# A change to a kernel

A Trainium2 kernel in raw Bass. Each change is traced through the code before it is run; then its result is given, and at the end why.

## The inputs

From the reference program:

~~~python
D_MODEL = 2048
BATCH = 1
SEQ = 256
DEPTH = 2
N_MIXERS = 2
PLE_DIM = 256
CONV_K = 31
FFN_CONV_K = 3
D_FF = 5632
DIFF_HEAD_DIM = 128
DIFF_HEADS = D_MODEL // (2 * DIFF_HEAD_DIM)
Q_BLOCK = 128
N_CONV_LAYERS = (DEPTH + 1) // 2
N_ATTN_LAYERS = DEPTH // 2
RMS_EPS = 1e-6
LN_EPS = 1e-5
MASK_VALUE = -1e30
kernel_name = "hybrid_conformer_conv_diff_attn_convffn"
_drawn_inputs = setup_inputs
def setup_inputs(seed: int = 0) -> dict:
    key = jax.random.key(seed)
    ks = jax.random.split(key, 32)
    D, F, dh = D_MODEL, D_FF, DIFF_HEAD_DIM
    na, nb = N_CONV_LAYERS, N_ATTN_LAYERS
    nrm = lambda k, shape, s: jax.random.normal(k, shape, jnp.float32) * s
    gain = lambda k, shape: 1.0 + 0.05 * jax.random.normal(k, shape, jnp.float32)
    return {
        "x": nrm(ks[0], (BATCH, SEQ, D), 1.0),
        "p": nrm(ks[1], (DEPTH, BATCH, SEQ, PLE_DIM), 1.0),
        "pre_mix_g": gain(ks[2], (DEPTH, D)),
        "post_mix_g": gain(ks[3], (DEPTH, D)),
        "conv_w_pw1": nrm(ks[4], (na, D, 2 * D), D ** -0.5),
        "conv_b_pw1": nrm(ks[5], (na, 2 * D), 0.02),
        "conv_w_dw": nrm(ks[6], (na, CONV_K, D), CONV_K ** -0.5),
        "conv_b_dw": nrm(ks[7], (na, D), 0.02),
        "conv_ln_g": gain(ks[8], (na, D)),
        "conv_ln_b": nrm(ks[9], (na, D), 0.02),
        "conv_w_pw2": nrm(ks[10], (na, D, D), D ** -0.5),
        "conv_b_pw2": nrm(ks[11], (na, D), 0.02),
        "attn_w_qkv": nrm(ks[12], (nb, D, 3 * D), D ** -0.5),
        "attn_lambda_q1": nrm(ks[13], (nb, dh), 0.1),
        "attn_lambda_k1": nrm(ks[14], (nb, dh), 0.1),
        "attn_lambda_q2": nrm(ks[15], (nb, dh), 0.1),
        "attn_lambda_k2": nrm(ks[16], (nb, dh), 0.1),
        "attn_subln_g": gain(ks[17], (nb, 2 * dh)),
        "attn_w_o": nrm(ks[18], (nb, D, D), D ** -0.5),
        "pre_ffn_g": gain(ks[19], (DEPTH, D)),
        "post_ffn_g": gain(ks[20], (DEPTH, D)),
        "ffn_w_in": nrm(ks[21], (DEPTH, D, 2 * F), D ** -0.5),
        "ffn_w_dw": nrm(ks[22], (DEPTH, FFN_CONV_K, 2 * F), FFN_CONV_K ** -0.5),
        "ffn_w_out": nrm(ks[23], (DEPTH, F, D), F ** -0.5),
        "ple_pre_g": gain(ks[24], (DEPTH, D)),
        "ple_w_gate": nrm(ks[25], (DEPTH, D, D), D ** -0.5),
        "ple_b_gate": nrm(ks[26], (DEPTH, D), 0.02),
        "ple_w_proj": nrm(ks[27], (DEPTH, PLE_DIM, D), PLE_DIM ** -0.5),
        "ple_post_g": gain(ks[28], (DEPTH, D)),
    }
def setup_inputs(seed=0):
    import zlib
    import numpy as np
    out = dict(_drawn_inputs(seed))
    spreads = {}
    factors = {'attn_lambda_q1': 64.0,
     'attn_lambda_k1': 54.752,
     'attn_subln_g': 2.691,
     'ple_pre_g': 4.48,
     'ple_b_gate': 24.143,
     'attn_lambda_q2': 6.281,
     'attn_lambda_k2': 6.853}
    for name, (base, spread) in spreads.items():
        noise = np.random.default_rng([zlib.crc32(name.encode()), seed]).standard_normal(out[name].shape)
        drawn = base * np.exp(spread * noise) if base else spread * noise
        out[name] = __import__('jax').numpy.asarray(drawn.astype(out[name].dtype))
    for name, factor in factors.items():
        out[name] = (out[name] * factor).astype(out[name].dtype)
    return out
~~~

## The kernel

This version passes the check below. Parts that the changes do not touch are left out, as marked.

~~~python
import math
from contextlib import ExitStack
import concourse.bass as bass
from concourse import mybir
F32 = mybir.dt.float32
F32R = mybir.dt.float32r
ALU = mybir.AluOpType
ACT = mybir.ActivationFunctionType
AX_X = mybir.AxisListType.X
P = 128
RING = 4
UNIT_KT = 2
UNIT_N = 512
PAIR_N = UNIT_N // 2
# ... lines 15 to 17 left out
class Tally:
    def __init__(self, sem):
        self.sem, self.n, self.loop = sem, 0, None
# ... lines 21 to 23 left out
    def value(self):
        return self.n if self.loop is None else self.loop[0] * self.loop[1] + self.n
# ... lines 26 to 33 left out
def trunk(nc, t, out):
    D = t["x"].shape[2]
    T = t["x"].shape[1]
    FF = t["ffn_w_out"].shape[1]
    DEPTH = t["p"].shape[0]
    PLE = t["p"].shape[3]
# ... lines 40 to 43 left out
    KT = D // P
    FT = FF // P
    HALVES = T // P
    NC = D // UNIT_N
    UPC = KT // UNIT_KT
    FUPC = FT // UNIT_KT
    PIECES = NC * HALVES
# ... lines 51 to 53 left out
    CH_GLU, CH_FFN, CH_QK = D // PAIR_N, FF // PAIR_N, D // PAIR_N
    ACT_PAIRS = 5
    PE_TAPS = 14
    WARM_UP, WARM = 6, 5
    GRING = 12
# ... lines 59 to 68 stand in the diff
        UNITS += units
    made_before, chunks = {}, 0
    for name in place:
# ... lines 72 to 78 stand in the diff
    HNORM = {"mix0": 0, "ffn0": 1, "ple0": 2, "mix1": 3, "ffn1": 4, "ple1": 5}
    BLOCKS, PV_LAG = HEADS * HALVES, 6
# ... lines 81 to 86 left out
    arena = -(-nc.sbuf_base // 32) * 32
    SLOT = 4096
    top = [arena + 4 * FT * 2 * T]
    nbytes = lambda shape: 4 * math.prod(shape[1:])
# ... lines 91 to 95 left out
    x_at = top[0]
# ... lines 97 to 101 left out
    ident = sb("ident", [P, P])
    ones = sb("ones", [P, P])
    p_rows = sb("p_rows", [P, HALVES, PLE])
    p_x = sb("p_x", [P, PLE // P, 2, T], F32R)
    stat = sb("stat", [P, HALVES, NC])
    hstat = sb("hstat", [P, HALVES, NC])
# ... lines 108 to 130 left out
    for layer in range(DEPTH):
# ... lines 132 to 142 left out
    def tenant(at, name, shape, dt=F32):
        assert at % 32 == 0
        return nc.alloc_sbuf_tensor_at(name, shape, dt, offset=at)
# ... lines 146 to 169 left out
    y_kept = tenant(x_at + nbytes([P, KT, T]), "y_kept", [P, PIECES, UNIT_N])
    x32 = tenant(x_at, "x32", [P, KT, T])
    xn = tenant(x_at + nbytes([P, KT, T]), "xn", [P, KT, T])
# ... lines 173 to 178 stand in the diff
    qk = tenant(arena, "qk", [P, HEADS, 4, T])
    v_sb = tenant(arena + 8 * SLOT, "v_sb", [P, HALVES, D])
    w_t = tenant(arena + 12 * SLOT, "w_t", [P, HEADS, 3, P])
    lam_rows = tenant(arena + 12 * SLOT, "lam_rows", [P, 4, P])
    score = tenant(arena + 15 * SLOT, "score", [P, 2, 2, T])
# ... lines 184 to 190 stand in the diff
            return ctx.enter_context(nc.semaphore(name))
        ps = ctx.enter_context(nc.psum_tensor("ps", [P, 8, UNIT_N], F32))
        tiles = ps[:].rearrange("p b (k t) -> p (b k) t", t=T)
# ... lines 194 to 197 left out
        units_used = sem("units_used")
        set_free = sem("set_free")
        consts_landed = {name: sem(f"consts_landed_{name}") for name in ("first", "second", "pool")}
        x_landed = [sem(f"x_landed{c}") for c in range(NC)]
        p_landed = sem("p_landed")
# ... lines 203 to 209 left out
        hstats_done = sem("hstats_done")
        var_ready = sem("var_ready")
        rstd_ready = sem("rstd_ready")
# ... lines 213 to 216 left out
        rstd_all_ready = sem("rstd_all_ready")
        p_turned = sem("p_turned")
        p_hi = sem("p_hi")
        p_ready = sem("p_ready")
        stats_done = sem("stats_done")
        h_updated = sem("h_updated")
# ... lines 223 to 228 stand in the diff
        x32_ready = sem("x32_ready")
        xn_ready = sem("xn_ready")
        glu_scaled = sem("glu_scaled")
        glu_done = sem("glu_done")
# ... lines 233 to 255 left out
        mid_hi = sem("mid_hi")
        mid_ready = sem("mid_ready")
# ... lines 258 to 263 stand in the diff
        sig_done = sem("sig_done")
# ... lines 265 to 276 left out
        lam_exps = sem("lam_exps")
# ... lines 278 to 284 stand in the diff
        def used(u):
            return u + RING
# ... lines 287 to 295 left out
        def wait_chunk(engine, name, c, half, units):
# ... lines 297 to 306 left out
        def glu_slot(u):
            return SLOT_OF[u % GRING]
# ... lines 309 to 324 left out
        def _(sp):
# ... lines 326 to 329 left out
            def token_stage(name, w, units, chunks_per_loop=1):
                wv = w.rearrange("(k p) n -> p k n", p=P)
                with sp.Fori(0, w.shape[1] // (UNIT_N * chunks_per_loop)) as i:
                    for n in range(chunks_per_loop * units):
                        cc, j = divmod(n, units)
                        u = place[name] + n
                        columns = bass.ds(i * (chunks_per_loop * UNIT_N) + cc * UNIT_N, UNIT_N)
                        load(i, chunks_per_loop * units, u,
                             [(raw[:, u % RING, q], wv[:, UNIT_KT * j + q, columns]) for q in range(UNIT_KT)])
            def feature_stage(name, w, blocks, chunks):
                wv = w.rearrange("(k p) (b n) -> p k b n", p=P, b=blocks)
# ... lines 341 to 347 left out
            def projection(layer, name, chunks):
                wv = t["ple_w_proj"][layer].rearrange("(k p) n -> p k n", p=P)
                for c in chunks:
# ... lines 351 to 356 stand in the diff
                if u >= GRING:
                    sp.wait_ge(glu_used, u - GRING + 1)
                for b in range(2):
                    sp.dma_start(wg[:, glu_slot(u), :, PAIR_N * b:PAIR_N * (b + 1)],
                                 wv[:, UNIT_KT * j:UNIT_KT * (j + 1), b, PAIR_N * c:PAIR_N * (c + 1)]).then_inc(glu_landed[glu_slot(u)], 16)
            rows = t["x"][0].rearrange("(h p) n -> p h n", p=P)
            def load_x(c):
                for n in range(2):
# ... lines 365 to 375 stand in the diff
                    sp.wait_ge(glu_used, max(n for n in range(CH_GLU * UPC) if glu_slot(n) == u) + 1)
                load(None, 0, u, [(raw[:, u % RING, q], wv[:, UNIT_KT * u + q, 0:UNIT_N]) for q in range(UNIT_KT)])
# ... lines 378 to 382 left out
            for layer in range(DEPTH):
# ... lines 384 to 391 left out
                wv = t["ple_w_gate"][layer].rearrange("(k p) n -> p k n", p=P)
# ... lines 393 to 397 left out
            for n in range(PIECES):
                c, half, columns = piece(n)
                sp.wait_ge(h_updated, PIECES * ADD["ple1"] + n + 1)
                sp.dma_start(rows[:, half, columns], h[:, half, columns]).then_inc(out_stored, 16)
            sp.wait_ge(out_stored, 16 * PIECES)
        @block.gpsimd
        def _(pool):
            nc.gpsimd.memset(ident[:], 0.0).then_inc(pool_consts, 1)
# ... lines 406 to 411 left out
            nc.gpsimd.memset(inv_d[:], 1.0 / D).then_inc(pool_consts, 1)
            load_constants(pool, "second")
# ... lines 414 to 419 stand in the diff
                pool.wait_ge(var_ready, powers[0])
                nc.gpsimd.tensor_tensor(dst, src, minus_half[:, 0:n], ALU.pow).then_inc(rstd_ready, 1)
# ... lines 422 to 424 left out
                pool.dma_start(bias[:], src.partition_broadcast(P)).then_inc(bias_landed, 16)
# ... lines 426 to 441 stand in the diff
                    pool.wait_ge(h_updated, PIECES * (ADD["ple0"] + 1))
# ... lines 443 to 452 left out
                if layer == 0:
                    pool.wait_ge(p_turned, 1)
                    pool.dma_start(p_rows[:], rows_of_p(1)).then_inc(p_landed, 16)
# ... lines 456 to 465 stand in the diff
                power(rstd[:], meansq[:], HALVES)
                power(rstd[:], meansq[:], HALVES)
        @block.scalar
        def _(act):
            act.sem_inc(stats_done, 1)
            act.sem_inc(hstats_done, 1)
            def split(i, per, first, n):
                for u in range(first, first + n):
                    act.wait_ge(landed[u % RING], plus(i, 32 * per // RING, 32 * (u // RING + 1)))
                    act.wait_ge(units_used, plus(i, per, slot_free(u)))
                    nc.scalar.copy(w_hi[:, u % RING], raw[:, u % RING]).then_inc(hi_split, 1)
# ... lines 477 to 483 left out
            def h_squares(norm, add=None, pieces=range(PIECES)):
                for n in pieces:
                    c, half, columns = piece(n)
                    if add is None:
                        act.wait_ge(x_landed[c], 32)
                    else:
                        act.wait_ge(h_updated, PIECES * ADD[add] + n + 1)
                    act.wait_ge(hstats_done, PIECES * HNORM[norm] + n + 1)
                    nc.scalar.activation(h_sink[:], h[:, half, columns], ACT.Square,
                                         accum_out=hstat[:, half, c:c + 1]).then_inc(hstats_done, 1)
            def x_high(left, scale, kts=range(KT)):
                for kt in kts:
                    if kt % 4 == 0:
                        act.wait_ge(turned, PIECES * (LEFT[left] - 1) + kt // 2 + 2)
                    nc.scalar.activation(x[:, kt, 0], tiles[:, turned_at(left, kt)], ACT.Copy, scale=scale(kt)).then_inc(x_hi, 1)
# ... lines 499 to 511 left out
            def new_h_behind(add, left, scale, first, project):
# ... lines 513 to 526 left out
            def keep_rstd(n, bank=6):
                act.wait_ge(spread, n)
                nc.scalar.copy(rstd_all[:], ps[:, bank, 0:T]).then_inc(rstd_all_ready, 1)
            def keep_columns(some):
                for g in some:
# ... lines 532 to 535 left out
                    nc.scalar.copy(dst[:, first:first + rows], ps[:, bank, at:at + rows]).then_inc(cols_ready, 1)
            keep_columns(range(1))
            h_squares("mix0", pieces=range(PIECES - HALVES))
            keep_columns(range(1, 2))
# ... lines 540 to 545 stand in the diff
                if c:
# ... lines 547 to 578 left out
            for p in range(PAIRS):
                gate_of(p)
                first_taps(p)
                if p == 2:
                    square(0)
                    square(1)
# ... lines 585 to 590 stand in the diff
                if 3 <= p < PAIRS - 1:
                    square(p - 1)
                if p == PAIRS - 3:
                    act.wait_ge(glu_used, CH_GLU * UPC - 2 * UPC + 6)
# ... lines 595 to 597 left out
            act.wait_ge(glu_used, CH_GLU * UPC)
            split(None, 0, 1, RING - 1)
            for g in range(KT // 2):
                act.wait_ge(scaled, g + 1)
                for kt in range(2 * g, 2 * g + 2):
# ... lines 603 to 608 stand in the diff
            def token_stage(name, add, biases=False, done=0):
                def post(i, c):
                    end = place[name] + UPC * (c + 1 if i is None else 1 + peeled)
                    def made(half):
                        if biases:
                            act.wait_ge(biased, c * HALVES + (half + 1))
                        else:
                            wait_chunk(act, name, c, half, plus(i, UPC, used(end)))
                    y_squares(c * HALVES + PIECES * ADD[add], lambda half: ps[:, c * HALVES + half], c, made)
                peeled = int(done > 0)
                if done:
# ... lines 620 to 625 stand in the diff
                    def project_early(c):
                        act.wait_ge(units_used, used(place["early1"] + c + 1))
                        nc.scalar.copy(z_early[:, :, UNIT_N * c:UNIT_N * (c + 1)],
                                       ps[:, 4 + 2 * c:6 + 2 * c]).then_inc(early_ready, 1)
                    new_h_behind("ple0", "mix1", lambda kt: col("pre_mix_g", KT + kt), place["qk"], project_early)
                    def qk_chunk(i, c, s, last):
# ... lines 632 to 638 left out
                        act.wait_ge(units_used, plus(i, per, used(first + UPC)))
                        nc.scalar.copy(qk[:, c], ps[:, 4 * s:4 * s + 4, T:2 * T]).then_inc(low_copied, 1)
# ... lines 641 to 660 left out
                    def copy_weights(b):
                        act.wait_ge(wts_turned, b + 1)
                        blocks = slice(0, 1) if b % 2 == 0 else slice(1, 3)
# ... lines 664 to 697 left out
                    token_stage("wo", "mix1", done=2)
                new_h(f"mix{layer}", f"ffn{layer}", lambda kt: col("pre_ffn_g", layer * KT + kt), place[f"up{layer}"])
# ... lines 700 to 708 stand in the diff
                        split(i, per, first + UPC + RING + k, 1)
                    split(i, per, first + 2 * RING, RING)
                    act.wait_ge(units_used, plus(i, per, used(first + UPC)))
                    act.wait_ge(mid_ready, c + (layer * CH_FFN + 1))
                    nc.scalar.copy(ext[:, :, FK - 1:], ps[:, 4 * s:4 * s + 4, T:2 * T]).then_inc(low_copied, 1)
# ... lines 714 to 720 left out
                    act.wait_ge(taps_done, c + (layer * CH_FFN + 1))
# ... lines 722 to 729 left out
                def down_chunk(i, c, cc, last):
                    per, first = 2 * FUPC, place[f"down{layer}"] + FUPC * (c if i is None else cc)
                    split(i, per, first + 2 * RING, FUPC - RING - 1)
                    y_squares(c * HALVES + PIECES * ADD[f"ffn{layer}"], lambda half: ps[:, c * HALVES + half], c,
                              lambda half: wait_chunk(act, f"down{layer}", c, half, plus(i, per, used(first + FUPC))))
# ... lines 735 to 744 left out
                def squares(c):
                    y_squares(c * HALVES + PIECES * ADD[f"ple{layer}"],
                              lambda half: z[:, half, bass.ds(c * UNIT_N, UNIT_N)], c,
# ... lines 748 to 776 stand in the diff
                        squares(c)
                    chunk(i, UPC, place[f"gates{layer}"] + (0 if i is not None else UPC * (c - 1)), post, tail)
# ... lines 779 to 788 left out
        def _(dve):
# ... lines 790 to 793 left out
            stats = [0]
            def split(i, per, first, n):
                for u in range(first, first + n):
                    dve.wait_ge(hi_split, plus(i, per, u + 1))
                    dve.wait_ge(units_used, plus(i, per, slot_free(u)))
                    nc.vector.tensor_tensor(w_lo[:, u % RING], raw[:, u % RING], w_hi[:, u % RING].bitcast(F32),
                                            ALU.subtract).then_inc(split_done, 1)
# ... lines 801 to 807 left out
            def inverse_root(partial, count):
                stats[0] += 1
                step.mark(nc.vector.tensor_reduce(ssum[:], partial[:], AX_X, ALU.add))
                dve.wait_ge(dve_step, step.value())
                nc.vector.tensor_scalar(meansq[:], ssum[:], 1.0 / count, RMS_EPS, ALU.mult, ALU.add).then_inc(var_ready, 1)
            def x_low(left, scale, kts=range(KT)):
                for kt in kts:
                    if kt % 2 == 0:
                        dve.wait_ge(x_hi, KT * LEFT[left] + kt + 2)
                    nc.vector.scalar_tensor_tensor(x[:, kt, 1], tiles[:, turned_at(left, kt)], scale(kt), x[:, kt, 0].bitcast(F32),
                                                   ALU.mult, ALU.subtract).then_inc(x_ready, 1)
# ... lines 819 to 828 left out
            def residual(source, pieces):
                for n in pieces:
                    c, half, columns = piece(n)
                    nc.vector.scalar_tensor_tensor(h[:, half, columns], source(c, half), rstd[:, half:half + 1],
                                                   h[:, half, columns], ALU.mult, ALU.add).then_inc(h_updated, 1)
# ... lines 834 to 846 left out
            def new_h_behind(source, left, scale, first):
# ... lines 848 to 1021 left out
            low_of(5)
# ... lines 1023 to 1028 stand in the diff
                    dve.wait_ge(bias_landed, 16)
                def post(i, c):
                    bank = lambda half: ps[:, c * HALVES + half]
                    if biases:
                        end = place[name] + UPC * (1 + int(done > 0) if i is not None else c + 1)
                        add_bias(c, lambda half: wait_chunk(dve, name, c, half, plus(i, UPC, used(end))), bank, bank)
# ... lines 1035 to 1045 left out
            for layer in range(DEPTH):
                if layer == 1:
# ... lines 1048 to 1112 left out
                    def head_norm(c):
                        dve.wait_ge(rstd_ready, stats[0])
                        dve.wait_ge(o_copied, BPC * (c + 1))
                        for half in range(HALVES):
                            part = hn[:, half, UNIT_N * c:UNIT_N * (c + 1)].rearrange("p (a e) -> p a e", e=2 * DH)
# ... lines 1118 to 1124 stand in the diff
                        if 1 <= a <= BLOCKS:
                            weights(a - 1)
# ... lines 1127 to 1151 left out
                def p_low(layer):
                    dve.wait_ge(p_hi, layer + 1)
# ... lines 1154 to 1160 stand in the diff
                    def ahead(k):
                        split(i, per, first + UPC + RING + k, 1)
# ... lines 1163 to 1173 left out
                    dve.wait_ge(dve_step, step.value())
# ... lines 1175 to 1194 left out
                def down_chunk(i, c, cc, last):
                    per, first = 2 * FUPC, place[f"down{layer}"] + FUPC * (c if i is None else cc)
                    split(i, per, first + 2 * RING, FUPC - RING - 1)
                    dve.wait_ge(gain_landed, 16 * (ADD[f"ffn{layer}"] + 1))
# ... lines 1199 to 1207 left out
                left, first = f"ple{layer}", place[f"gate{layer}"]
# ... lines 1209 to 1233 stand in the diff
                            wait_chunk(dve, f"gate{layer}", 0, half, used(place[f"gate{layer}"] + UPC))
                        else:
                            end = place[f"gates{layer}"] + UPC * (c if i is None else 1)
                            wait_chunk(dve, f"gates{layer}", c - 1, half, plus(i, UPC, used(end)))
                    if i is not None or c:
                        dve.wait_ge(z_done, c * HALVES + PIECES * layer)
                    if i is None and not c:
                        dve.wait_ge(bias_landed, 16 * (layer + 2))
                        dve.wait_ge(gain_landed, 16 * (ADD[f"ple{layer}"] + 1))
# ... lines 1243 to 1250 stand in the diff
                        nc.vector.tensor_tensor(part, part, sig[:, half], ALU.mult).then_inc(z_done, 1)
                    times_gain(c * HALVES + PIECES * ADD[f"ple{layer}"], c,
# ... lines 1253 to 1268 left out
        def _(pe):
            pe.sem_inc(units_used, RING)
            mm = nc.tensor.matmul
# ... lines 1272 to 1278 left out
            def turn_h(add, chunks):
                left = {"ffn0": "ple0", "ffn1": "ple1"}.get(add)
                for c in chunks:
                    for n in range(4 * HALVES):
                        half, kt = (0, n) if n < 4 else (1, n - 4)
                        kt += 4 * c
                        if n == 0:
                            pe.wait_ge(h_updated, PIECES * ADD[add] + HALVES * c + 1)
                        if n == 2:
                            pe.wait_ge(h_updated, PIECES * ADD[add] + HALVES * (c + 1))
                        ins = nc.tensor.transpose(tiles[:, turned_at(left, kt), P * half:P * (half + 1)], h[:, half, P * kt:P * (kt + 1)], ident[:])
                    ins.then_inc(turned, HALVES)
# ... lines 1291 to 1327 left out
            def token_unit(u, bank, kts, operand, start, stop, between=lambda: None):
# ... lines 1329 to 1340 left out
            def token_chunk(i, first, bank, left=None, between=lambda j: None, start_with=4):
                for j in range(UPC):
                    u = first + j
                    if left is not None:
                        pe.wait_ge(x_ready, KT * LEFT[left] + max(2 * j + 2, start_with))
                    pe.wait_ge(split_done, plus(i, UPC, is_split(u)))
                    token_unit(u, bank, (2 * j, 2 * j + 1), x, j == 0, j == UPC - 1)
                    between(j)
            def token_stage(name, left, start_with=4):
                with pe.Fori(0, NC) as i:
                    token_chunk(i, place[name], lambda half: ps[:, i * HALVES + half], left, start_with=start_with)
# ... lines 1352 to 1357 left out
            def turn_x(c):
# ... lines 1359 to 1361 left out
                for kt in range(4 * c, 4 * c + 4):
                    for half in range(HALVES):
                        ins = nc.tensor.transpose(tiles[:, KT // 2 + kt % (KT // 2), P * half:P * (half + 1)],
                                                  h[:, half, P * kt:P * (kt + 1)], ident[:])
                    if kt % 2 == 1:
# ... lines 1367 to 1373 stand in the diff
                        ins = mm(ps[:, 4 * (c % 2) + f, 0:T], wg[:, glu_slot(u), q, P * f:P * (f + 1)], source[:, kt],
                                 start=kt == 0, stop=kt == KT - 1)
                return ins
            def keep_warm(n, bank):
                for _ in range(n):
                    mm(ps[:, bank, 0:P], ident[:], ident[:], start=True, stop=True)
# ... lines 1380 to 1384 left out
            for j in range(UPC):
                pe.wait_ge(x32_ready, UNIT_KT * (j + 1))
# ... lines 1387 to 1394 left out
            for j in range(UPC):
                glu_unit(0, j, (1, 3), x32).then_inc(glu_used, 1)
                if j == 0:
                    pe.wait_ge(pool_consts, 6)
                    spread_statistic(4, 1)
# ... lines 1400 to 1407 stand in the diff
                        pe.wait_ge(shift_ready, 1)
                    if c >= 2:
                        pe.wait_ge(glu_done, 2 * (c - 2) + q + 1)
                    for j in range(UPC):
                        if c == 1 and q == 0:
                            pe.wait_ge(xn_ready, UNIT_KT * (j + 1))
                        ins = glu_unit(c, j, (q, 2 + q), xn)
                        if c == 1 and q == 0 and j == 4:
                            pe.wait_ge(glu_done, 2)
                            pe.wait_ge(v_done, 1)
                            mm(ps[:, 0, 0:T], inv_p[:], vq[:, 0, 0], start=True, stop=True).then_inc(shift_made, 1)
                        if q == 1:
                            ins.then_inc(glu_used, 1)
# ... lines 1421 to 1445 left out
            for n in range(PE_TAPS):
                if n == PE_TAPS - 3:
                    stats_of(PAIRS - 2)
                ins = mm(ps[:, 6, 0:T], tap_diag[:, n], u_ext[:, PAIRS - 1, CK - PE_TAPS + n:CK - PE_TAPS + n + T],
# ... lines 1450 to 1459 stand in the diff
                        u = place["early1"] + c
                        pe.wait_ge(split_done, is_split(u))
                        pe.wait_ge(biased, 2 * PIECES - 2 * (EARLY[1] - 1 - c))
                        token_unit(u, lambda half: ps[:, 4 + 2 * c + half], (0, 1), p_x, True, True)
# ... lines 1464 to 1470 stand in the diff
                        if j == UPC - 1:
                            pe.wait_ge(rstd_all_ready, 3)
# ... lines 1473 to 1533 left out
                def turn_p(layer):
                    pe.wait_ge(p_landed, 16 * (layer + 1))
                    for k in range(PLE // P):
                        for half in range(HALVES):
                            ins = nc.tensor.transpose(tiles[:, 14 + k, P * half:P * (half + 1)],
                                                      p_rows[:, half, P * k:P * (k + 1)], ident[:])
                    ins.then_inc(p_turned, 1)
# ... lines 1541 to 1550 stand in the diff
                        pe.wait_ge(p_ready, layer + 1)
                        pe.wait_ge(rstd_all_ready, (2, 4)[layer])
                feature_stage(f"up{layer}", f"ffn{layer}", CH_FFN, embedding_rows)
                with pe.Fori(0, NC // 2) as i:
                    for cc in range(2):
                        for j in range(FUPC):
                            u = place[f"down{layer}"] + cc * FUPC + j
                            if cc == 0:
                                pe.wait_ge(mid_ready, CH_FFN * layer + j + 2)
                            pe.wait_ge(split_done, i * (2 * FUPC) + is_split(u))
                            token_unit(u, lambda half: ps[:, i * 4 + (2 * cc + half)], (2 * j, 2 * j + 1), mid, j == 0, j == FUPC - 1)
# ... lines 1562 to 1600 stand in the diff
        "conv_ln_b", "conv_w_pw2", "conv_b_pw2", "attn_w_qkv", "attn_lambda_q1", "attn_lambda_k1",
# ... lines 1602 to 1617 left out
~~~

## The check

Each version is built for the chip and then run in the instruction-level simulator with its race detector on. The run must end, and the outputs must be finite and agree with the reference within bounds. A version can fail by a data race, a semaphore race, a deadlock, NaN or inf, wrong values, a read of memory that it has not written, or a refusal by the build. The simulator fills memory that was never written with NaN and refuses most reads of bytes that still belong to an earlier tile. The race detector takes semaphore waits and drains, with what follows from them, as order. Queue order serves between TensorE's matmuls and transposes, except in the row-tile case below; on another engine it does not order a compute instruction's write after an earlier compute instruction's read, whatever the distance. It also counts as data races, when nothing orders them, two engines on one PSUM bank and 32-partition quadrant, reads included; two matmuls from different row tiles of one tiling mode into one bank and quadrant; and two Pool instructions in which different Q7 cores both read or both write the same 16 partitions, the cores being counted from each operand's start partition. A wait on an engine's compute instruction covers its earlier compute instructions. Most reads of SBUF or PSUM bytes last written under another tensor's name are refused, padding included.

## Change 1, to the kernel above

~~~diff
--- before.py
+++ after.py
@@ -59,10 +59,10 @@
     PAIRS = 2 * CH_GLU
     SUMMED = PAIRS - 2
     SLOT_OF = (6, 10, 7, 11, 0, 4, 8, 1, 2, 3, 5, 9)
-    EARLY = (0, 2)
+    EARLY = (2, 2)
     place, UNITS = {}, 0
     for name, units in (("pw2", NC * UPC),
-                        ("up0", CH_FFN * UPC), ("down0", NC * FUPC), ("proj0", NC), ("gate0", UPC), ("gates0", (NC - 1) * UPC),
+                        ("up0", CH_FFN * UPC), ("down0", NC * FUPC), ("proj0", NC - EARLY[0]), ("gate0", UPC), ("gates0", (NC - 1) * UPC),
                         ("early1", EARLY[1]), ("qk", CH_QK * UPC), ("v", NC * UPC), ("wo", NC * UPC),
                         ("up1", CH_FFN * UPC), ("down1", NC * FUPC), ("proj1", NC - EARLY[1]), ("gate1", UPC), ("gates1", (NC - 1) * UPC)):
         place[name] = UNITS
@@ -72,7 +72,7 @@
         stage = name.rstrip("01")
         if name == "pw2" or stage in ("down", "gate", "early", "proj", "gates", "v", "wo"):
             made_before[name] = chunks
-            chunks += {"gate": 1, "gates": NC - 1, "early1": EARLY[1], "proj1": NC - EARLY[1]}.get(name if name in ("early1", "proj1") else stage, NC)
+            chunks += {"gate": 1, "gates": NC - 1, "early1": EARLY[1], "proj": NC - EARLY[1]}.get(name if name == "early1" else stage, NC)
     sets_before = {"up0": 0, "qk": CH_FFN, "up1": CH_FFN + CH_QK}
     ADD = {"mix0": 0, "ffn0": 1, "ple0": 2, "mix1": 3, "ffn1": 4, "ple1": 5}
     LEFT = {"ln": 0, "ffn0": 1, "ple0": 2, "mix1": 3, "attn": 4, "ffn1": 5, "ple1": 6}
@@ -173,6 +173,8 @@
     tap_diag = tenant(x_at, "tap_diag", [P, PE_TAPS, P])
     wg = tenant(raw_at, "wg", [P, GRING, UNIT_KT, UNIT_N])
     z = tenant(arena, "z", [P, HALVES, D])
+    p_32 = tenant(arena + 5 * SLOT - nbytes([P, PLE // P, T]), "p_32", [P, PLE // P, T])
+    w_early = tenant(x_at + 4 * nbytes([P, 2, T]), "w_early", [P, EARLY[0], UNIT_KT, UNIT_N])
     z_early = tenant(arena + 16 * SLOT, "z_early", [P, HALVES, EARLY[1] * UNIT_N])
     sig = tenant(arena + 9 * SLOT, "sig", [P, HALVES, UNIT_N])
     bias = tenant(arena + 14 * SLOT, "bias", [P, D])
@@ -184,7 +186,8 @@
     probs = tenant(arena + 21 * SLOT, "probs", [P, 2, T])
     wts = tenant(arena + 21 * SLOT + SLOT // 2, "wts", [P, 2, T])
     assert top[0] <= nc.sbuf_usable_end, (top[0], nc.sbuf_usable_end)
-    z_saved = nc.dram_tensor("z_saved", [P, HALVES, EARLY[1] * UNIT_N], F32, kind="Internal").ap()
+    z_saved = [nc.dram_tensor(f"z_saved{layer}", [P, HALVES, EARLY[layer] * UNIT_N], F32, kind="Internal").ap()
+               for layer in range(DEPTH)]
     ctx = ExitStack()
     with ctx:
         def sem(name):
@@ -223,6 +226,7 @@
         low_copied = sem("low_copied")
         gates_ready = sem("gates_ready")
         glu_landed = [sem(f"glu_landed{s}") for s in range(GRING)]
+        half_landed = [sem(f"half_landed{u}") for u in range(UPC)]
         glu_used = sem("glu_used")
         first_half = sem("first_half")
         x_turned = sem("x_turned")
@@ -258,6 +262,9 @@
         biased = sem("biased")
         proj_ready = sem("proj_ready")
         y_moved = sem("y_moved")
+        early_loaded = sem("early_loaded")
+        p_copied = sem("p_copied")
+        early_made = sem("early_made")
         early_ready = sem("early_ready")
         early_stored = sem("early_stored")
         early_landed = sem("early_landed")
@@ -278,7 +285,7 @@
         dve_step = sem("dve_step")
         out_stored = sem("out_stored")
         def turned_at(left, kt):
-            homes = {"ple0": (12, 0, 12, 4), "ple1": (12, 8, 12, 4)}.get(left)
+            homes = {"ple0": (12, 8, 12, 4), "ple1": (12, 8, 12, 4)}.get(left)
             return kt if homes is None else homes[kt // 4] + kt % 4
         def projected(layer, c):
             return sum(NC - EARLY[n] for n in range(layer)) + c - EARLY[layer]
@@ -351,6 +358,11 @@
                     u = place[name] + c - chunks[0]
                     load(None, 0, u, [(raw[:, u % RING, q], wv[:, q, UNIT_N * c:UNIT_N * (c + 1)])
                                       for q in range(UNIT_KT)])
+            def load_first(u, f):
+                wv = t["conv_w_pw1"][0].rearrange("(k p) (b n) -> p k b n", p=P, b=2)
+                for q in range(UNIT_KT):
+                    sp.dma_start(wg[:, glu_slot(u), q].rearrange("p (b n) -> p b n", b=2)[:, :, P * f:P * (f + 1)],
+                                 wv[:, UNIT_KT * u + q, :, P * f:P * (f + 1)]).then_inc(glu_landed[glu_slot(u)] if f else half_landed[u], 16)
             def load_glu(u):
                 c, j = divmod(u, UPC)
                 wv = t["conv_w_pw1"][0].rearrange("(k p) (b n) -> p k b n", p=P, b=2)
@@ -365,11 +377,20 @@
                     columns = slice(UNIT_N * c + PAIR_N * n, UNIT_N * c + PAIR_N * (n + 1))
                     sp.dma_start(h[:, :, columns], rows[:, :, columns]).then_inc(x_landed[c], 16)
             load_constants(sp, "first")
-            for units, c in (((), 0), ((0,), 1), ((1, 2), 2), ((3, 4), 3), (range(5, CH_GLU * UPC), None)):
+            for units, c in (((), 0), ((0, 1), 1), ((2, 3), 2), ((4, 5), 3), ((6, 7), None)):
                 for u in units:
-                    load_glu(u)
+                    load_first(u, 0)
                 if c is not None:
                     load_x(c)
+            for u in range(UPC):
+                load_first(u, 1)
+            for u in range(UPC, CH_GLU * UPC):
+                load_glu(u)
+                if u == GRING + 2 * UPC:
+                    sp.wait_ge(glu_used, 2 * UPC)
+                    wv = t["ple_w_proj"][0].rearrange("(k p) n -> p k n", p=P)
+                    for c in range(EARLY[0]):
+                        sp.dma_start(w_early[:, c], wv[:, :, UNIT_N * c:UNIT_N * (c + 1)]).then_inc(early_loaded, 16)
             wv = t["conv_w_pw2"][0].rearrange("(k p) n -> p k n", p=P)
             for u in range(UPC):
                 if u < RING:
@@ -414,6 +435,7 @@
             pool.wait_ge(x_landed[1], 32)
             load_constants(pool, "pool")
             rows_of_p = lambda layer: t["p"][layer, 0].rearrange("(h p) n -> p h n", p=P)
+            pool.dma_start(p_rows[:], rows_of_p(0)).then_inc(p_landed, 16)
             powers = [0]
             def power(dst, src, n):
                 powers[0] += 1
@@ -426,16 +448,17 @@
             pool.wait_ge(pool_consts, 6)
             power(rstd[:], meansq[:], HALVES)
             pool.wait_ge(glu_used, UPC)
-            pool.dma_start(p_rows[:], rows_of_p(0)).then_inc(p_landed, 16)
             load_gain(t["post_mix_g"][0])
             pool.wait_ge(cols_turned, len(groups))
             load_bias(t["conv_b_pw2"][0])
             power(rstd[:], meansq[:], HALVES)
+            pool.wait_ge(early_ready, EARLY[0])
+            pool.dma_start(z_saved[0][:], z_early[:]).then_inc(early_stored, 16)
             power(rstd[:], meansq[:], HALVES)
             for layer in range(DEPTH):
                 if layer == 1:
-                    pool.wait_ge(early_ready, EARLY[1])
-                    pool.dma_start(z_saved[:], z_early[:]).then_inc(early_stored, 16)
+                    pool.wait_ge(early_ready, EARLY[0] + EARLY[1])
+                    pool.dma_start(z_saved[1][:], z_early[:]).then_inc(early_stored, 16)
                     power(rstd[:], meansq[:], HALVES)
                     for k, n in enumerate(("q1", "k1", "q2", "k2")):
                         pool.dma_start(lam_rows[:, k], t[f"attn_lambda_{n}"][0].partition_broadcast(P)).then_inc(lam_landed, 16)
@@ -456,10 +479,9 @@
                 pool.wait_ge(mid_ready, CH_FFN * (layer + 1) + 1)
                 load_gain(t["post_ffn_g"][layer])
                 power(rstd[:], meansq[:], HALVES)
-                if layer == 1:
-                    pool.wait_ge(early_stored, 16)
-                    pool.wait_ge(units_used, used(place["down1"] + NC * FUPC))
-                    pool.dma_start(z[:, :, 0:EARLY[1] * UNIT_N], z_saved[:]).then_inc(early_landed, 16)
+                pool.wait_ge(early_stored, 16 * (layer + 1))
+                pool.wait_ge(units_used, used(place[f"down{layer}"] + NC * FUPC))
+                pool.dma_start(z[:, :, 0:EARLY[layer] * UNIT_N], z_saved[layer][:]).then_inc(early_landed, 16)
                 pool.wait_ge(h_updated, PIECES * (ADD[f"ffn{layer}"] + 1))
                 load_gain(t["ple_post_g"][layer])
                 load_bias(t["ple_b_gate"][layer])
@@ -540,6 +562,8 @@
             h_squares("mix0", pieces=range(PIECES - HALVES, PIECES))
             keep_rstd(1, 4)
             keep_columns(range(2, len(groups)))
+            act.wait_ge(p_turned, 1)
+            nc.scalar.copy(p_32[:], ps[:, 4].rearrange("p (k t) -> p k t", t=T)).then_inc(p_copied, 1)
             act.wait_ge(cols_ready, len(groups))
             def gate_of(p):
                 c, q = divmod(p, 2)
@@ -585,6 +609,9 @@
                     for n in range(PE_TAPS):
                         nc.scalar.activation(tap_diag[:, n], ident[:], ACT.Copy,
                                              scale=wconv[:, (CK - PE_TAPS + n) * KT + PAIRS - 1:(CK - PE_TAPS + n) * KT + PAIRS]).then_inc(diags_made, 1)
+                if p == 9:
+                    act.wait_ge(p_copied, 1)
+                    nc.scalar.copy(p_x[:, :, 0], p_32[:]).then_inc(p_hi, 1)
                 if p == 1:
                     act.wait_ge(shift_made, 1)
                     nc.scalar.copy(nshift[:], ps[:, 0, 0:T]).then_inc(shift_ready, 1)
@@ -603,6 +630,8 @@
                     nc.scalar.activation(vq[:, kt, 0], vq[:, kt, 0], ACT.Silu, bias=col("conv_ln_b", kt),
                                          scale=col("conv_ln_g", kt)).then_inc(silu_ln, 1)
                 act.wait_ge(silu_ln, 2 * g + 2)
+                if g == 2:
+                    act.wait_ge(early_made, 1)
                 nc.scalar.copy(x[:, 2 * g:2 * g + 2, 0], vq[:, 2 * g:2 * g + 2, 0]).then_inc(x_hi, 2)
                 if g in (3, 5):
                     split(None, 0, RING + g // 2 - 1, 1)
@@ -620,6 +649,10 @@
                     chunk(None, 0, place[name], lambda: post(None, 0), done=done)
                 with act.Fori(0, NC - peeled) as i:
                     chunk(i, UPC, place[name] + UPC * peeled, lambda: post(i, i + 1 if peeled else i))
+            act.wait_ge(early_made, 1)
+            for c in range(EARLY[0]):
+                b = 5 - 2 * c
+                nc.scalar.copy(z_early[:, :, UNIT_N * c:UNIT_N * (c + 1)], ps[:, b:b + 2]).then_inc(early_ready, 1)
             token_stage("pw2", "mix0", biases=True, done=2)
             for layer in range(DEPTH):
                 if layer == 1:
@@ -700,9 +733,9 @@
                 def p_high(layer):
                     act.wait_ge(p_turned, layer + 1)
                     nc.scalar.copy(p_x[:, :, 0], tiles[:, 14:16]).then_inc(p_hi, 1)
+                keep_rstd((3, 5)[layer])
                 if layer == 0:
-                    p_high(0)
-                keep_rstd((3, 5)[layer])
+                    act.wait_ge(early_stored, 16)
                 def up_chunk(i, c, s):
                     per, first = 2 * UPC, place[f"up{layer}"] + UPC * s
                     def ahead(k):
@@ -748,29 +781,13 @@
                               lambda half: act.wait_ge(z_done, c * HALVES + (PIECES * layer + half + 1)))
                 def project(c):
                     act.wait_ge(units_used, used(place[f"proj{layer}"] + c - EARLY[layer] + 1))
-                    b = (2, 0)[layer] + 2 * (c % 2)
+                    b = 2 * (c % 2)
                     nc.scalar.copy(z[:, :, UNIT_N * c:UNIT_N * (c + 1)], ps[:, b:b + 2]).then_inc(proj_ready, 1)
                 gain_of = lambda kt: col("ple_pre_g", layer * KT + kt)
                 first = place[f"gate{layer}"]
+                new_h_behind(f"ffn{layer}", f"ple{layer}", gain_of, first, lambda c: project(EARLY[layer] + c))
                 if layer == 0:
-                    split(None, 0, first, 1)
-                    project(0)
-                    split(None, 0, first + 1, 1)
-                    x_high(f"ple{layer}", gain_of, range(0, 4))
-                    project(1)
-                    x_high(f"ple{layer}", gain_of, range(4, 8))
-                    h_squares(f"ple{layer}", f"ffn{layer}", range(0, 4))
-                    split(None, 0, first + 2, 1)
-                    project(2)
-                    split(None, 0, first + 3, 1)
-                    project(3)
-                    x_high(f"ple{layer}", gain_of, range(8, KT))
-                    split(None, 0, first + RING, 2)
-                    h_squares(f"ple{layer}", f"ffn{layer}", range(4, PIECES))
-                    split(None, 0, first + RING + 2, 2)
                     p_high(1)
-                else:
-                    new_h_behind("ffn1", "ple1", gain_of, first, lambda c: project(EARLY[1] + c))
                 def gate(i, c, tail=0):
                     def post():
                         sigmoid(c)
@@ -1023,6 +1040,8 @@
             low_of(6)
             split(None, 0, RING + 1, 1)
             low_of(7)
+            dve.wait_ge(p_hi, 1)
+            nc.vector.tensor_tensor(p_x[:, :, 1], p_32[:], p_x[:, :, 0].bitcast(F32), ALU.subtract).then_inc(p_ready, 1)
             def token_stage(name, add, biases=False, done=0):
                 dve.wait_ge(gain_landed, 16 * (ADD[add] + 1))
                 if biases:
@@ -1118,7 +1137,7 @@
                             nc.vector.tensor_tensor(part, part, orstd[:, 2 * c:2 * c + 2, half].unsqueeze(2).to_broadcast([P, 2, 2 * DH]),
                                                     ALU.mult).then_inc(hn_ready, 1)
                     head_gain = lambda kt: lam[:, 6 + kt % 2:7 + kt % 2]
-                    dve.wait_ge(early_stored, 16)
+                    dve.wait_ge(early_stored, 32)
                     for a in range(STEPS):
                         if a > PV_LAG:
                             copy_o(a - PV_LAG - 1)
@@ -1154,7 +1173,7 @@
                     nc.vector.tensor_tensor(p_x[:, :, 1], tiles[:, 14:16], p_x[:, :, 0].bitcast(F32),
                                             ALU.subtract).then_inc(p_ready, 1)
                 if layer == 0:
-                    p_low(0)
+                    dve.wait_ge(early_stored, 16)
                 def up_chunk(i, c, s):
                     per, first = 2 * UPC, place[f"up{layer}"] + UPC * s
                     number = c + (layer * CH_FFN + 1)
@@ -1209,25 +1228,9 @@
                 gain_of = lambda kt: col("ple_pre_g", layer * KT + kt)
                 kept = lambda c, half: y_kept[:, c * HALVES + half]
                 dve.wait_ge(y_moved, PIECES * (layer + 1))
+                new_h_behind(kept, left, gain_of, first)
                 if layer == 0:
-                    dve.wait_ge(dve_step, step.value())
-                    dve.wait_ge(rstd_ready, stats[0])
-                    residual(kept, range(PIECES // 2))
-                    split(None, 0, first - 1, 2)
-                    x_low(left, gain_of, range(0, 4))
-                    split(None, 0, first + 1, 1)
-                    x_low(left, gain_of, range(4, 8))
-                    residual(kept, range(PIECES // 2, PIECES))
-                    split(None, 0, first + 2, 2)
-                    x_low(left, gain_of, range(8, KT))
-                    split(None, 0, first + RING, 2)
-                    dve.wait_ge(hstats_done, PIECES * (HNORM[left] + 1) + 1)
-                    inverse_root(hstat, D)
-                    split(None, 0, first + RING + 2, 2)
-                    dve.wait_ge(rstd_ready, stats[0])
                     p_low(1)
-                else:
-                    new_h_behind(kept, left, gain_of, first)
                 def gate_post(i, c):
                     def made(half):
                         if i is None and not c:
@@ -1243,8 +1246,7 @@
                     add_bias(c, made, lambda half: ps[:, c * HALVES + half], lambda half: sig[:, half],
                              lambda half: rstd[:, half:half + 1])
                     dve.wait_ge(proj_ready, projected(layer, NC))
-                    if layer == 1:
-                        dve.wait_ge(early_landed, 16)
+                    dve.wait_ge(early_landed, 16 * (layer + 1))
                     for half in range(HALVES):
                         dve.wait_ge(sig_done, c * HALVES + (PIECES * layer + half + 1))
                         part = z[:, half, bass.ds(c * UNIT_N, UNIT_N)]
@@ -1367,7 +1369,10 @@
                         ins.then_inc(x_turned, 1)
             def glu_unit(c, j, blocks, source):
                 u = UPC * c + j
-                pe.wait_ge(glu_landed[glu_slot(u)], 32 * (u // GRING + 1))
+                if c == 0 and 0 in blocks:
+                    pe.wait_ge(half_landed[u], 32)
+                else:
+                    pe.wait_ge(glu_landed[glu_slot(u)], 32 * (u // GRING + 1))
                 for q in range(UNIT_KT):
                     kt = UNIT_KT * j + q
                     for f in blocks:
@@ -1400,8 +1405,16 @@
                 if j == 1:
                     pe.wait_ge(consts_landed["pool"], 16 * (n_parts - len(groups[0][0]) - len(groups[1][0])))
                     turn_columns(range(2, len(groups)))
+                    pe.wait_ge(rstd_all_ready, 1)
+                    pe.wait_ge(p_landed, 16)
+                    for k in range(PLE // P):
+                        for half in range(HALVES):
+                            turned_p = nc.tensor.transpose(tiles[:, 8 + k, P * half:P * (half + 1)],
+                                                           p_rows[:, half, P * k:P * (k + 1)], ident[:])
+                    turned_p.then_inc(p_turned, 1)
             pe.wait_ge(rstd_all_ready, 1)
             pe.wait_ge(cols_ready, len(groups))
+            pe.wait_ge(p_copied, 1)
             for c in range(1, CH_GLU):
                 for q in range(2):
                     if c == 2:
@@ -1450,10 +1463,21 @@
                          start=n == 0, stop=n == PE_TAPS - 1)
             ins.then_inc(pe_taps, 1)
             stats_of(PAIRS - 1).then_inc(moments, 1)
-            keep_warm(WARM, 5)
+            def project_early(c, half):
+                for k in range(PLE // P):
+                    ins = mm(ps[:, 5 - 2 * c + half], p_32[:, k, P * half:P * (half + 1)], w_early[:, c, k],
+                             start=k == 0, stop=k == PLE // P - 1)
+                return ins
+            pe.wait_ge(early_loaded, 16 * EARLY[0])
+            project_early(0, 0)
             spread_statistic(7, 2)
-            keep_warm(WARM, 5)
-            token_stage("pw2", "ln", 2)
+            project_early(0, 1)
+            project_early(1, 0)
+            project_early(1, 1).then_inc(early_made, 1)
+            token_chunk(None, place["pw2"], lambda half: ps[:, half], "ln", start_with=2)
+            pe.wait_ge(early_ready, EARLY[0])
+            with pe.Fori(0, NC - 1) as i:
+                token_chunk(i, place["pw2"] + UPC, lambda half: ps[:, (i + 1) * HALVES + half])
             for layer in range(DEPTH):
                 if layer == 1:
                     for c in range(EARLY[1]):
@@ -1464,7 +1488,7 @@
                     turn_h("ple0", range(NC // 2))
                     def between_qk(j):
                         if j == 2:
-                            pe.wait_ge(early_ready, EARLY[1])
+                            pe.wait_ge(early_ready, EARLY[0] + EARLY[1])
                             turn_h("ple0", range(NC // 2, NC))
                         if j == 6:
                             spread_statistic(6, 4)
@@ -1541,10 +1565,8 @@
                 def embedding_rows(j):
                     if j == 1:
                         turn_h(f"mix{layer}", range(NC // 2, NC))
-                    if j == 4 and layer == 0:
-                        turn_p(0)
-                    if j == 4 and layer == 1:
-                        keep_warm(2, 7)
+                    if j == 4:
+                        keep_warm(4, 7)
                     if j == 5:
                         spread_statistic(6, (3, 5)[layer])
                     if j == UPC - 1:
@@ -1562,39 +1584,22 @@
                 def project(c, between=lambda: None):
                     u = place[f"proj{layer}"] + c - EARLY[layer]
                     pe.wait_ge(split_done, is_split(u))
-                    if c < 2:
-                        pe.wait_ge(y_moved, PIECES * layer + 2 * c + 4)
-                    elif layer == 0:
-                        pe.wait_ge(proj_ready, c - 1)
-                    else:
-                        pe.wait_ge(y_moved, PIECES * layer + 2 * (c % 2) + 2)
-                    token_unit(u, lambda half: ps[:, (2, 0)[layer] + 2 * (c % 2) + half], (0, 1), p_x, True, True, between)
+                    pe.wait_ge(y_moved, PIECES * layer + 2 * (c % 2) + 2)
+                    token_unit(u, lambda half: ps[:, 2 * (c % 2) + half], (0, 1), p_x, True, True, between)
+                project(2)
+                project(3, lambda: turn_h(f"ffn{layer}", range(1)))
+                turn_h(f"ffn{layer}", range(1, NC // 2))
+                pe.wait_ge(proj_ready, projected(layer, 3))
+                keep_warm(WARM, 0)
+                def rest_of_h(j):
+                    if j == 2:
+                        pe.wait_ge(proj_ready, projected(layer, NC))
+                        turn_h(f"ffn{layer}", range(NC // 2, NC))
+                    if j == 5 and layer == 0:
+                        turn_p(1)
+                token_chunk(None, place[f"gate{layer}"], lambda half: ps[:, half], f"ple{layer}", rest_of_h)
                 if layer == 0:
-                    project(0)
-                    project(1)
-                    turn_h("ffn0", range(NC // 2))
-                    project(2)
-                    project(3)
-                    def rest_of_h(j):
-                        if j == 0:
-                            pe.wait_ge(proj_ready, projected(0, 3))
-                            turn_h("ffn0", range(NC // 2, NC))
-                        if j == 5:
-                            turn_p(1)
-                    token_chunk(None, place["gate0"], lambda half: ps[:, half], "ple0", rest_of_h, start_with=KT // 2)
-                    pe.wait_ge(proj_ready, projected(0, NC))
                     pe.wait_ge(p_ready, 2)
-                else:
-                    project(2)
-                    project(3, lambda: turn_h("ffn1", range(1)))
-                    turn_h("ffn1", range(1, NC // 2))
-                    pe.wait_ge(proj_ready, projected(1, 3))
-                    keep_warm(WARM, 0)
-                    def rest_of_h(j):
-                        if j == 2:
-                            pe.wait_ge(proj_ready, projected(1, NC))
-                            turn_h("ffn1", range(NC // 2, NC))
-                    token_chunk(None, place["gate1"], lambda half: ps[:, half], "ple1", rest_of_h)
                 with pe.Fori(0, NC - 1) as i:
                     token_chunk(i, place[f"gates{layer}"], lambda half: ps[:, (i + 1) * HALVES + half])
 _INS = ["x", "p", "pre_mix_g", "post_mix_g", "conv_w_pw1", "conv_b_pw1", "conv_w_dw", "conv_b_dw", "conv_ln_g",
~~~

### Trace

1. Hunks in order.
 - `EARLY = (2, 2)`; `proj0` shrinks from 4 units to 2; the chunk table gives "proj" 2.
 - New tenants `p_32` (2048 B), `w_early` (8192 B); two `z_saved` DRAM tensors.
 - New semaphores `half_landed[0..7]`, `early_loaded`, `p_copied`, `early_made`; `turned_at("ple0")` becomes (12, 8, 12, 4).
 - SP: chunk 0 of pw1 loads in halves; `w_early` loads after unit 28.
 - Pool: `p_rows` loads earlier; layer 0 spills `z_early` and refills it into `z`.
 - ACT: copy of bank 4 to `p_32`, `p_x` high at p == 9, wait at g == 2, `z_early` copies, `early_stored` wait, `new_h_behind` in both layers.
 - DVE: `p_x` low from `p_32`, `early_stored` and `early_landed` waits.
 - PE: half waits, transposes of p into bank 4, `project_early` on banks 5, 6, 3, 4, peeled pw2 chunk, common ple code.

2. Unit numbers. pw2 0..31, up0 32..207, down0 208..295, proj0 296..297, gate0 298..305, gates0 306..329, early1 330..331, qk from 332. Loop strides are 8, 16 or 44, multiples of RING = 4, so `u % RING` keeps its slot at any base. `projected(0, 3)` = 1, `projected(0, NC)` = 2, `projected(1, 3)` = 3, matching two `proj_ready` increments per layer. The table lookup for "proj0" and "proj1" gives 2. The calls to `projection` are left out; the helper's `c - chunks[0]` fits either range.

3. Do the half loads cover what PE reads? `load_first(u, f)` writes n columns 128f..128f+127 of both b blocks, which are blocks f and 2+f of `glu_unit`. Each q adds 16, so `half_landed[u]` reaches 32 for f = 0 and `glu_landed` 32 for f = 1. The pass with (1, 3) waits `32 * (0 // GRING + 1)` = 32, after f = 1. Unit 12 reuses its slot after `glu_used` ≥ 1, which comes from the second pass, after the first in queue order. Unit 12 then brings the slot to 64, matching `u // GRING + 1` = 2. Closed.

4. `w_early` spans x_at+8192 to x_at+16384: x32 kt 8..15, and x kt 4..7. `tap_diag` ends at 14·512 = 7168; xn begins at 16384. The load comes after `load_glu(28)`, which already waits for `glu_used` ≥ 17; 16 is chunk 1 complete. Chunk 1 waited for all `xn_ready`, so readers of x32 are past, on PE by queue and on the xn producer by that wait. PE reads after `early_loaded` ≥ 32, both DMAs complete. Overwriting begins with x[:, 4:6, 0] at g == 2, behind `act.wait_ge(early_made, 1)`, raised by the last early matmul; g = 0, 1 touch only bytes under 8192. The low halves follow `x_hi`. Closed.

5. `p_32` spans arena+18432 to 20480. Is it someone else's? The allocation of `u_ext` is left out; 16 rows of T + 30 words would take 18304 bytes, just under it, so the placement looks measured, though not proved. Writer: ACT after `p_turned` ≥ 1. Readers: PE after `p_copied`, ACT at p == 9 after `p_copied`, DVE after `p_hi`. All under the same name. The later mid writes come after the up0 product, whose PE work waits for `p_ready` ≥ 1, raised by DVE's read.

6. Bank 4 in chunk 0. `spread_statistic(4, 1)` writes it, ACT reads in `keep_rstd(1, 4)`, and PE waits `rstd_all_ready` ≥ 1 before transposing p there. ACT reaches that copy without needing column groups 2 and up, so no cycle. Other writes in chunk 0 go to banks 1 and 3. Chunk 1 would write bank 4, after `pe.wait_ge(p_copied, 1)`. The banks of `turn_columns` are left out. `p_rows` has no earlier reader, and its second load waits for `p_turned` ≥ 1.

7. Early projection. Operands are fp32 SBUF, stationary 128 columns, moving 512, output one bank: legal. `start` at k = 0 clears only that bank, as the Trainium skill's PSUM page states of the zero region. Bank 5 was GLU pair 15; `stats_of(PAIRS - 1)` precedes, needing that pair's v. Bank 6 held PE taps of the same pair, consumed by that v, and `project_early(0, 1)` comes later still. Banks 3 and 4 are written after the spread of statistic 2. Could moments or the mean live in bank 3 or 4? Those lines are left out; nothing printed places them there. ACT copies c = 0 from 5:7, c = 1 from 3:5, matching PE. Chunk 0 of pw2 writes banks 0 and 1; chunk 1 waits for `early_ready` ≥ 2. Bank 7 belongs to the spread.

8. Does ACT stall? It waits `early_made` at g == 2; PE reaches it after spread 2, which Pool serves before waiting `early_ready`. PE's chunk 0 needs all x, which ACT makes before its z copies, and splits 5..7, which follow those copies; the copies need only `early_made`. Pool's third power follows `early_ready` ≥ 2, already met by then. No cycle.

9. `z_early`, slots 16 and 17, lies under mid (22 slots). ACT and DVE both wait `early_stored` ≥ 16 before up0. The second spill is issued after Pool itself waited for 16, so neither 16 nor 32 can mix increments. DVE in attention now waits for 32. ACT's second write to `z_early` follows its own wait for 16. The bias ends exactly at slot 16.
 Refill: Pool waits `early_stored` ≥ 16·(layer+1) and all down units, then writes z columns 0..1023. ACT writes columns 1024 and up. DVE waits `early_landed` 16, then 32; the second DMA is issued a layer later.

10. ple0. project(2) writes banks 0, 1 after `y_moved` ≥ 2; project(3) banks 2, 3 after ≥ 4. ACT copies with b = 0 and 2. kt 0..3 go to banks 6, 7, kt 4..7 to 4, 5. At j == 2 `x_ready` ≥ 6 covers kt 0..3, so tiles 12..15 may be rewritten; tiles 4..7 (banks 2, 3) follow both `proj_ready`. At j == 5 `turn_p(1)` writes tiles 14, 15, holding kt 10, 11: `x_ready` ≥ 12 covers them. gates0 reaches bank 7 after `pe.wait_ge(p_ready, 2)`.
 `p_high(1)` overwrites `p_x` after `p_turned` ≥ 2, behind the projections on PE.

11. Could ACT or DVE wait for p before splitting gate0 units 0..5? `new_h_behind` is left out in part; the removed layer-0 code split units up to `first + RING + 3`, and both layers share the same `gate` that follows. No cycle can be shown.

12. `keep_warm(4, 7)` at j == 4 of up0 takes the place of `turn_p(0)`, which wrote the same bank at the same point; no reader of p remains there. The peeled pw2 loop uses bases 8 + 8i and banks 2..7, with `plus(i, UPC, is_split(u))` for units 8..31. x is complete from chunk 0's `x_ready` ≥ 16. DVE's `p_low(1)` and ACT's `p_high(1)` keep one increment each per layer.

13. No fault follows from the printed lines. The riskiest new access is `w_early` over x32 and x; it is closed by `glu_used` ≥ 16 in front and `act.wait_ge(early_made, 1)` at g == 2 behind. Remaining doubt: hidden tenants at slot 16 during pw2 and the banks of the moments. The forecast is a pass.

Verdict before the run: it passes the check (chance of passing: 75 in 100).

### Result

The version passed the check. It also gave the right result on a Trainium2 chip.

## Why change 1 passed

A near version failed with a data race:

~~~text
PsumBankConflict: PSUM bank conflict (core 0): PE WRITE(ps) and the earlier Activation READ(ps) both use PSUM bank 6, partitions 0-31, and nothing orders them: the earlier instruction is Activation instruction #104 and engine PE is only synchronized with Activation instructions through #82.
Prior Instruction I-2801 : ACT Activation wait:S[glu_done]>=5 out=[dt.float32@glu_gate_90_set:[[512, 128], [1, 256]]] in=[dt.float32@ps_set+3072:[[4096, 128], [1, 256]], dt.float32@cols_72_set+54:[[706, 128], [1, 1]], 1, 0] func=ActivationFunctionType.Sigmoid  update:S[gates_ready]++1
[cut]
~~~

From that version to this one (the hunks that bear on the fault; 3 others are left out):

~~~diff
--- before.py
+++ after.py
@@ -563,4 +563,6 @@
             keep_rstd(1, 4)
             keep_columns(range(2, len(groups)))
+            act.wait_ge(p_turned, 1)
+            nc.scalar.copy(p_32[:], ps[:, 4].rearrange("p (k t) -> p k t", t=T)).then_inc(p_copied, 1)
             act.wait_ge(cols_ready, len(groups))
             def gate_of(p):
@@ -609,6 +611,4 @@
                                              scale=wconv[:, (CK - PE_TAPS + n) * KT + PAIRS - 1:(CK - PE_TAPS + n) * KT + PAIRS]).then_inc(diags_made, 1)
                 if p == 9:
-                    act.wait_ge(p_turned, 1)
-                    nc.scalar.copy(p_32[:], ps[:, 6:8, T:2 * T]).then_inc(p_copied, 1)
                     act.wait_ge(p_copied, 1)
                     nc.scalar.copy(p_x[:, :, 0], p_32[:]).then_inc(p_hi, 1)
@@ -1406,6 +1406,14 @@
                     pe.wait_ge(consts_landed["pool"], 16 * (n_parts - len(groups[0][0]) - len(groups[1][0])))
                     turn_columns(range(2, len(groups)))
+                    pe.wait_ge(rstd_all_ready, 1)
+                    pe.wait_ge(p_landed, 16)
+                    for k in range(PLE // P):
+                        for half in range(HALVES):
+                            turned_p = nc.tensor.transpose(tiles[:, 8 + k, P * half:P * (half + 1)],
+                                                           p_rows[:, half, P * k:P * (k + 1)], ident[:])
+                    turned_p.then_inc(p_turned, 1)
             pe.wait_ge(rstd_all_ready, 1)
             pe.wait_ge(cols_ready, len(groups))
+            pe.wait_ge(p_copied, 1)
             for c in range(1, CH_GLU):
                 for q in range(2):
@@ -1418,11 +1426,4 @@
                             pe.wait_ge(xn_ready, UNIT_KT * (j + 1))
                         ins = glu_unit(c, j, (q, 2 + q), xn)
-                        if c == 4 and q == 0 and j == 0:
-                            pe.wait_ge(p_landed, 16)
-                            for k in range(PLE // P):
-                                for half in range(HALVES):
-                                    turned_p = nc.tensor.transpose(ps[:, 6 + k, T + P * half:T + P * (half + 1)],
-                                                                   p_rows[:, half, P * k:P * (k + 1)], ident[:])
-                            turned_p.then_inc(p_turned, 1)
                         if c == 1 and q == 0 and j == 4:
                             pe.wait_ge(glu_done, 2)
~~~

The easiest place to break was where the embedding rows are transposed into PSUM.

The near version did it at `c == 4 and q == 0 and j == 0`, into `ps[:, 6 + k, T + ...]`. PE had then waited only for `glu_done` >= 2 * (4 - 2) + 0 + 1 = 5, that is pairs 0 to 4. Pair 6 (c = 3, q = 0) has its gate in bank 4 + 2 = 6. The message's Sigmoid reads `ps_set+3072`, and 3072 / 512 = 6, at columns 0 to 255. The PE write is likely the k = 0 transpose; its line is cut. Separate columns do not help: by the check's rule and the PSUM page, the unit is bank and quadrant.

This version transposes into `tiles[:, 8 + k]`, bank 4, during chunk 0. The earlier occupants are finished: the turned x by the `x32_ready` waits up to 16, the spread statistic by `pe.wait_ge(rstd_all_ready, 1)`. ACT empties the bank after `p_turned`. `pe.wait_ge(p_copied, 1)` stands before the loop over c from 1, whose odd chunks write bank 4. The unsafe transpose and its late copy at `p == 9` are gone.

The trace in hindsight. The forecast was right. Step 6 decided it: `rstd_all_ready` before the transposes and `p_copied` before chunk 1. It did not name the turned x in bank 4, which the `x32_ready` waits close.

Step 6, "Other writes in chunk 0 go to banks 1 and 3": that holds only for the GLU products of the second pass; the GLU products of the chunk as a whole use banks 0 to 3.

Step 8, "splits 5..7, which follow those copies": ACT splits unit RING + 5 // 2 - 1 = 5 at g == 5, before the copies; only 6 and 7 follow. The absence of a cycle stands.

Steps 5, 6, 7 and 11 rested partly on left-out lines: the place of `u_ext`, the banks of `turn_columns` and of the moments, and `new_h_behind`. The pass settles those doubts for the simulator.

To carry over. When transposes are slipped into a running matmul pipeline, list every pending reader of each target bank, other columns included, and check that the semaphore value already waited for reaches that reader's pair.
